# A change to a kernel

A Trainium2 kernel in raw Bass. Each change is traced through the code before it is run; then its result is given, and at the end why.

## The inputs

From the reference program:

~~~python
D_MODEL = 1024
BATCH = 1
SEQ = 2048
DEPTH = 1
CHUNK = 64
ROPE_THETA = 10000.0
A_HEADS = 8
A_KV_HEADS = 2
A_HEAD_DIM = 64
A_WINDOW = 128
A_WINDOW_CHUNKS = A_WINDOW // CHUNK
B_HEADS = 4
B_HEAD_DIM = 64
B_V_DIM = 2 * B_HEAD_DIM
Q_BLOCK = 128
N_GROUPS = 4
EXPERTS_PER_GROUP = 8
N_EXPERTS = N_GROUPS * EXPERTS_PER_GROUP
TOP_K = 2
EXPERT_FF = 512
ALPHA = (2.0 * DEPTH) ** 0.25
BETA = (8.0 * DEPTH) ** -0.25
LN_EPS = 1e-5
RMS_EPS = 1e-5
NEG_INF = -1e30
A_Q_W = A_HEADS * A_HEAD_DIM
A_KV_W = A_KV_HEADS * A_HEAD_DIM
B_QK_W = B_HEADS * 2 * B_HEAD_DIM
B_V_W = B_HEADS * B_V_DIM
GATE_W = 2 * D_MODEL
IN_SIZES = [A_Q_W, A_KV_W, A_KV_W, B_QK_W, B_QK_W, B_V_W, GATE_W]
IN_W = sum(IN_SIZES)
IN_SPLITS = [int(v) for v in np.cumsum(IN_SIZES[:-1])]
kernel_name = 'hybrid_swa_sink_diffattn_hmoe_deepnorm'
_drawn_inputs = setup_inputs
def setup_inputs(seed: int = 0) -> dict:
    key = jax.random.key(seed)
    ks = jax.random.split(key, 24)
    L, D = DEPTH, D_MODEL
    f32 = jnp.float32
    nrm = lambda k, shape, std: (jax.random.normal(k, shape, f32) * std)
    x = jax.random.normal(ks[0], (BATCH, SEQ, D), f32)
    offs = jax.random.randint(ks[1], (BATCH, 1), 0, 1024, dtype=jnp.int32)
    positions = (jnp.arange(SEQ, dtype=jnp.int32)[None, :] + offs).astype(jnp.int32)
    return {
        'x': x,
        'positions': positions,
        'w_in': nrm(ks[2], (L, D, IN_W), D ** -0.5),
        'b_gate': nrm(ks[3], (L, GATE_W), 0.02),
        'sinks': nrm(ks[4], (L, A_HEADS), 0.5),
        'lambda_q1': nrm(ks[5], (L, B_HEAD_DIM), 0.1),
        'lambda_k1': nrm(ks[6], (L, B_HEAD_DIM), 0.1),
        'lambda_q2': nrm(ks[7], (L, B_HEAD_DIM), 0.1),
        'lambda_k2': nrm(ks[8], (L, B_HEAD_DIM), 0.1),
        'subln_g': 1.0 + nrm(ks[9], (L, B_V_DIM), 0.02),
        'w_proj_a': nrm(ks[10], (L, A_Q_W, D), BETA * A_Q_W ** -0.5),
        'w_proj_b': nrm(ks[11], (L, B_V_W, D), BETA * B_V_W ** -0.5),
        'w_out': nrm(ks[12], (L, D, D), BETA * D ** -0.5),
        'ln1_g': 1.0 + nrm(ks[13], (L, D), 0.02),
        'ln1_b': nrm(ks[14], (L, D), 0.02),
        'w_group': nrm(ks[15], (L, D, N_GROUPS), D ** -0.5),
        'b_group': nrm(ks[16], (L, N_GROUPS), 0.01),
        'w_router': nrm(ks[17], (L, D, N_EXPERTS), D ** -0.5),
        'b_router': nrm(ks[18], (L, N_EXPERTS), 0.01),
        'w_gate_up': nrm(ks[19], (L, N_EXPERTS, D, 2 * EXPERT_FF), D ** -0.5),
        'w_down': nrm(ks[20], (L, N_EXPERTS, EXPERT_FF, D), BETA * EXPERT_FF ** -0.5),
        'ln2_g': 1.0 + nrm(ks[21], (L, D), 0.02),
        'ln2_b': nrm(ks[22], (L, D), 0.02),
    }
def setup_inputs(seed=0):
    import zlib
    import numpy as np
    out = dict(_drawn_inputs(seed))
    spreads = {}
    factors = {'b_gate': 8.0,
     'sinks': 200.0,
     'lambda_q1': 176.275,
     'lambda_k1': 3.495,
     'lambda_q2': 4.37,
     'lambda_k2': 5.533,
     'subln_g': 20.618,
     'b_group': 22.554,
     'b_router': 15.597,
     'ln2_g': 20.683,
     'ln2_b': 21.381,
     'w_proj_a': 4.61}
    for name, (base, spread) in spreads.items():
        noise = np.random.default_rng([zlib.crc32(name.encode()), seed]).standard_normal(out[name].shape)
        drawn = base * np.exp(spread * noise) if base else spread * noise
        out[name] = __import__('jax').numpy.asarray(drawn.astype(out[name].dtype))
    for name, factor in factors.items():
        out[name] = (out[name] * factor).astype(out[name].dtype)
    return out
~~~

## The kernel

This version passes the check below. Parts that the changes do not touch are left out, as marked.

~~~python
import math
from contextlib import ExitStack
import numpy as np
import concourse.bass as bass
from concourse import mybir
from concourse.alu_op_type import AluOpType as ALU
F32 = mybir.dt.float32
F32R = mybir.dt.float32r
I32 = mybir.dt.int32
ACT = mybir.ActivationFunctionType
AX = mybir.AxisListType
P = 128
SEQ = 2048
D = 1024
KD = D // P
NT = SEQ // P
# ... lines 17 to 20 left out
A_KV = 2
B_HEADS = 4
BV = 128
NG = 4
EPG = 8
NE = NG * EPG
# ... lines 27 to 35 left out
B_V = B_HEADS * BV
QKV = A_Q + 2 * A_K + 2 * B_QK + B_V
GATE = 2 * D
BANK = 512
GROUPS = [(0, 512, 0), (512, 128, 128), (768, 512, 0), (1280, 512, 0), (1792, 0, 512)]
NPIECE = 2 * B_QK // P
MAXT = (2 * SEQ) // P + NE - 1
class Phase:
    def __init__(self, nc, name):
        self.nc, self.name, self.ctx, self.used = nc, name, ExitStack(), []
# ... lines 46 to 54 left out
    def sb(self, name, shape, dt=F32):
        return self.ctx.enter_context(self.nc.sbuf_tensor(f"{self.name}_{name}", shape, dt))
    def ps(self, name, shape, dt=F32):
        return self.ctx.enter_context(self.nc.psum_tensor(f"{self.name}_{name}", shape, dt))
    def sem(self, name):
        self.used.append(self.nc.alloc_semaphore(f"{self.name}_{name}"))
        return self.used[-1]
# ... lines 62 to 65 left out
RAW = 4
# ... lines 67 to 94 left out
def project_phase(nc, x, w_in, positions, inv_freq, sinks, w_hi, w_lo, cos_t, sin_t, nsin_t, ident, xt_hi, xt_lo, qk_hi, qk_lo, v_hi, v_lo, oa,
# ... lines 96 to 107 left out
    with Phase(nc, "j") as ph:
# ... lines 109 to 131 left out
        ang, tmp, red, turns, counted = (buf.rearrange("p (t d) -> p t d", d=HALF) for buf in
                                         (by_cos[:, 0, :], by_cos[:, 1, :], *(t[:].rearrange("p t d -> p (t d)") for t in (sin_t, cos_t, nsin_t))))
# ... lines 134 to 138 left out
        pa = [ph.ps(f"pa{g}", [P, BANK]) for g in range(A_KV)]
# ... lines 140 to 146 left out
        stored, last_stored = ph.sem("stored"), ph.sem("last_stored")
# ... lines 148 to 191 left out
        def _(sp):
# ... lines 193 to 204 left out
            def load_w(j, q):
                ks_, cs, raw = part_of(j, q)
                if j:
                    sp.wait_ge(w_los[q], j)
                rows = slice(q * QK * P, (q + 1) * QK * P)
                sp.dma_start(raw, w_in[0, rows, cs].rearrange("(k p) n -> p k n", p=P)).then_inc(w_loaded[q], 16)
            def load_chunk0():
# ... lines 212 to 214 left out
                for half, src in ((0, qk_hi), (1, qk_lo)):
                    rows = slice(half * HD, (half + 1) * HD)
                    for dst, ksrc, piece in ((chunk0.q, src, 0), (chunk0.kh, qk_hi, B_HEADS), (chunk0.kl, qk_lo, B_HEADS)):
                        sp.dma_start(f(dst[rows]), ksrc[piece:piece + 1, :, 0:BANK].rearrange("a (m p) n -> p (a m) n", m=2)).then_inc(chunk0.qk_in, 16)
                for n, lam in enumerate(lambdas):
                    sp.dma_start(chunk0.lam[:, n, :], lam.to_broadcast([P, HD])).then_inc(chunk0.lam_in, 16)
                for n, src in enumerate((v_hi, v_lo)):
                    sp.dma_start(f(chunk0.v[:, :, n, :]), src[0:BANK // P, :, 0:BV].rearrange("t p n -> p t n")).then_inc(chunk0.v_in, 16)
                for k in range(RAW0):
                    sp.dma_start(chunk0.raw[:, k, :], w_in[0, k * P:(k + 1) * P, QKV:QKV + BANK]).then_inc(chunk0.raw_in, 16)
                sp.dma_start(f(chunk0.xh[:, 0, :]), xt_hi[0]).then_inc(chunk0.x_in, 16)
                sp.dma_start(f(chunk0.xl[:, 0, :]), xt_lo[0]).then_inc(chunk0.x_in, 16)
# ... lines 227 to 230 left out
            sp.dma_start(freq[:], inv_freq.to_broadcast([P, HALF])).then_inc(tables_in, 16)
# ... lines 232 to 239 left out
            with nc.allow_non_contiguous_dma("every other head's sink"):
                for s in range(2):
                    for c in range(2):
                        for g in range(A_KV):
                            sp.dma_start(sink[s * CHUNK:(s + 1) * CHUNK, g, 2 * c:2 * c + 2],
                                         sinks[:, g * GH + s:(g + 1) * GH:2].to_broadcast([CHUNK, 2])).then_inc(sink_in, 16)
# ... lines 246 to 267 left out
            sp.dma_start(v_hi[NT - 1], f(vh[:])).then_inc(last_stored, 16)
            sp.dma_start(v_lo[NT - 1], f(vl[:])).then_inc(last_stored, 16)
# ... lines 270 to 272 left out
            sp.wait_ge(last_stored, 64)
# ... lines 274 to 283 left out
        def _(pe):
            pe.sem_inc(transposed, 2)
            def group(t, u, j):
                first = isinstance(t, int) and t == 0
# ... lines 288 to 310 left out
            def turn(t, r, last_tile):
                n = 4 * t + r
                pe.wait_ge(rotated, n + 3)
                if r < 2 or last_tile:
                    pe.wait_ge(qk_lo_done, n + 2)
                elif r == 2:
                    after(pe, p_lo, 2 * t)
                else:
                    pe.wait_ge(qk_lo_done, n + 1)
                for c in range(GROUPS[ROT[r]][1] // P):
                    last = nc.tensor.transpose(pt_of(r, last_tile)[:, c * P:(c + 1) * P], by_cos[:, r % 2, c * P:(c + 1) * P], ident[:])
                last.then_inc(transposed, 1)
# ... lines 323 to 447 left out
        def _(act):
# ... lines 449 to 473 left out
            def tile(t, i, u, last):
                first = isinstance(t, int) and t == 0
# ... lines 476 to 553 left out
                act.dma_start(v_hi[bass.ds(t, 1)].rearrange("a p n -> p (a n)"), f(vh[:])).then_inc(stored, 16)
                act.dma_start(v_lo[bass.ds(t, 1)].rearrange("a p n -> p (a n)"), f(vl[:])).then_inc(stored, 16)
# ... lines 556 to 568 left out
        def _(dve):
# ... lines 570 to 577 left out
            def low_w(j):
                for q in range(SLOTS):
                    ks_, cs, raw = part_of(j, q)
                    dve.wait_ge(w_his, SLOTS * j + q + 1)
                    nc.vector.tensor_tensor(low_of(j, ks_), raw, f(high_of(j, ks_)), ALU.subtract).then_inc(w_los[q], 1)
# ... lines 583 to 620 left out
            def tile(t, i, u, last):
                first = isinstance(t, int) and t == 0
                def next_x(half):
                    low_x(t + 1, 1 - u, half)
                def rotate(r):
# ... lines 626 to 634 left out
                    src = bank[:, 0:w].rearrange("p (h s d) -> p h s d", h=n, s=2)
# ... lines 636 to 641 left out
                    done = nc.vector.tensor_tensor(out[:, :, 1, :], src[:, :, 0, :],
# ... lines 643 to 724 left out
            for n, out in enumerate((red, turns)):
# ... lines 726 to 738 left out
                if n == 0:
                    low_x(0, 0, 0)
                    low_x(0, 0, 1)
# ... lines 742 to 748 stand in the diff
    AHEAD = 3
    groups = [(i * P + P + BANK - 1) // BANK for i in range(NQ)]
    before = [sum(groups[:i]) for i in range(NQ + 1)]
    GB = before[NQ]
# ... lines 753 to 755 left out
    steps = [(i, g) for i in range(NQ) for g in range(groups[i])]
    first_step = before[:NQ]
# ... lines 758 to 795 left out
    with Phase(nc, "b") as ph:
# ... lines 797 to 808 left out
        g_out = ph.sb("g_out", [P, 2, BANK])
# ... lines 810 to 825 left out
        po = ph.ps("po", [P, 2 * BV])
        pg = ph.ps("pg", [P, BANK])
        g_raw_in, g_x_in, g_bias_in, g_stored = ph.sems("g_raw_in", RAW), ph.sems("g_x_in", 2), ph.sems("g_bias_in", 2), ph.sems("g_stored", 2)
# ... lines 829 to 831 left out
        scores, copied, biased, exped = ph.sem("scores"), ph.sem("copied"), ph.sem("biased"), ph.sem("exped")
        combined, turned, t_hi, t_lo = ph.sem("combined"), ph.sem("turned"), ph.sem("t_hi"), ph.sem("t_lo")
# ... lines 834 to 840 stand in the diff
            def part(src, h, piece, c):
                return src[h + piece:h + piece + 1, :, c * BANK:(c + 1) * BANK].rearrange("a (m p) n -> p (a m) n", m=MAPS)
            def load_q(h, c):
                if h:
                    sp.wait_ge(scores, SB * (h - 1) + MAPS * before[4 * c + 4])
                for half, src in ((0, qk_hi), (1, qk_lo)):
                    sp.dma_start(f(qs[c][half * HD:(half + 1) * HD]), part(src, h, 0, c)).then_inc(qk_loaded[c], 16)
            def load_k(h, c):
                if h:
                    sp.wait_ge(scores, SB * (h - 1) + MAPS * (before[NQ - 1] + c) + MAPS)
                for half in range(2):
                    rows = slice(half * HD, (half + 1) * HD)
                    sp.dma_start(f(kh[c][rows]), part(qk_hi, h, B_HEADS, c)).then_inc(qk_loaded[c], 16)
                    sp.dma_start(f(kl[c][rows]), part(qk_lo, h, B_HEADS, c)).then_inc(qk_loaded[c], 16)
            def load_v(h, c):
                if h:
                    sp.wait_ge(pv, GB * (h - 1) + before[NQ - 1] + c + 1)
                ts, vc = slice(4 * c, 4 * c + 4), slice(h * BV, (h + 1) * BV)
                sp.dma_start(f(vhl[c][:, :, 0, :]), v_hi[ts, :, vc].rearrange("t p n -> p t n")).then_inc(v_loaded[c], 16)
                sp.dma_start(f(vhl[c][:, :, 1, :]), v_lo[ts, :, vc].rearrange("t p n -> p t n")).then_inc(v_loaded[c], 16)
            def load_w(h, k):
                if KD * h + k >= RAW:
                    sp.wait_ge(g_w_lo, KD * h + k + 1 - RAW)
                at_w = QKV + h * BANK
                sp.dma_start(g_raw[:, k % RAW, :], w_in[0, k * P:(k + 1) * P, at_w:at_w + BANK]).then_inc(g_raw_in[k % RAW], 16)
            def load_x(h, t):
                if NT * h + t >= 2:
                    sp.wait_ge(g_product, NT * h + t - 1)
                sp.dma_start(f(g_xh[:, t % 2, :]), xt_hi[t]).then_inc(g_x_in[t % 2], 16)
                sp.dma_start(f(g_xl[:, t % 2, :]), xt_lo[t]).then_inc(g_x_in[t % 2], 16)
            def load_bias(h):
                if h >= 2:
                    sp.wait_ge(g_biased, NT * (h - 1))
                sp.dma_start(g_bias[:, h % 2, :], b_gate[:, h * BANK:(h + 1) * BANK].to_broadcast([P, BANK])).then_inc(g_bias_in[h % 2], 16)
# ... lines 875 to 883 left out
            for h in range(B_HEADS):
                for n in range(GB):
# ... lines 886 to 897 left out
                    if nxt < B_HEADS:
# ... lines 899 to 906 left out
                        for k in range(RAW, KD):
                            if n == split_at[k - RAW] + 1:
                                load_w(nxt, k)
                        if n in (37, 39):
                            load_v(nxt, (37, 39).index(n))
                    for u in ended_at[n]:
                        if u + 2 < NT:
                            load_x(h, u + 2)
                        elif nxt < B_HEADS and u + 2 == NT:
                            load_x(nxt, 0)
                if nxt < B_HEADS:
                    for k in range(RAW, KD):
                        if split_at[k - RAW] + 1 >= GB:
# ... lines 920 to 927 stand in the diff
            pool.wait_ge(mask_step, 1)
            nc.gpsimd.memset(mask_f[0:1, 0, 0:CHUNK], 1.0).then_inc(mask_step, 1)
            nc.gpsimd.memset(mask_f[0:1, 1, CHUNK:P], NEG).then_inc(mask_step, 1)
            for h in range(B_HEADS):
                for i in range(NQ):
                    k = NQ * h + i
# ... lines 934 to 937 left out
                    if k < NQ * B_HEADS - 1:
                        pool.wait_ge(added, k + 1)
                        pool.dma_start(ob[i * P:(i + 1) * P, h * BV:(h + 1) * BV], o[:, i % 2, :]).then_inc(stored[i % 2], 16)
            for u in range(2):
                pool.wait_ge(stored[u], 16 * ((NQ // 2) * B_HEADS - u))
        @block.tensor
        def _(pe):
            pe.wait_ge(mask_step, 4)
            def scores_of(h, i, g):
                ks = keys(i, g)
                diag = ks.stop == (i + 1) * P
                if i == 0 and h == 0:
                    pe.wait_ge(chunk0.qk_in, 96)
# ... lines 951 to 963 left out
            def turn(h, i, g):
                n = GB * h + before[i] + g
                pe.wait_ge(combined, n + 1)
                if n >= 2:
                    pe.wait_ge(t_lo, n - 1)
                ks = keys(i, g)
                for c in range(ks.start, ks.stop, P):
                    last = nc.tensor.transpose(pt[n % 2][:, c - ks.start:c - ks.start + P], at[:, n % 2, c - ks.start:c - ks.start + P], ident[:])
                last.then_inc(turned, 1)
            def gate(h, n, half):
                for u, q in gate_at.get((n, half), ()):
                    k, part = q // 3, q % 3
                    if q == 0:
                        if NT * h + u:
                            pe.wait_ge(g_x_in[u % 2], 32 * (NT // 2 * h + u // 2 + u % 2))
                        else:
                            pe.wait_ge(chunk0.x_in, 32)
# ... lines 981 to 991 left out
            def values_of(h, i, g):
# ... lines 993 to 995 left out
                if g == 0 and NQ * h + i:
                    pe.wait_ge(scaled, NQ * h + i)
                if i == 0 and h == 0:
                    pe.wait_ge(chunk0.v_in, 32)
# ... lines 1000 to 1027 left out
        def _(act):
            def exps(h, i, m):
                u, L = i % (AHEAD + 1), (i + 1) * P
                act.wait_ge(biased, NQ * h + i + 1)
# ... lines 1032 to 1044 left out
            def high_w(h, k):
# ... lines 1046 to 1049 left out
                if KD * h + k < RAW0:
                    act.wait_ge(chunk0.raw_in, 16 * RAW0)
                else:
                    act.wait_ge(g_raw_in[k % RAW], 16 * (KD // RAW * h + k // RAW + (k % RAW >= RAW0)))
                nc.scalar.activation(g_wh[:, k, :], g_raw[:, k % RAW, :], ACT.Copy).then_inc(g_w_hi, 1)
            def gate_out(h, u):
                t = NT * h + u
# ... lines 1057 to 1063 stand in the diff
            nc.scalar.activation(lam_exp[:], lam_sum[:], ACT.Exp).then_inc(lam_ready, 1)
            for h in range(B_HEADS):
                for n, (i, g) in enumerate(steps):
# ... lines 1067 to 1069 left out
                    elif n == 0 and h:
                        finish(h - 1, NQ - 1)
                    for k in range(KD):
                        if split_at[k] == n and h + 1 < B_HEADS:
# ... lines 1074 to 1076 left out
                    for more, j, m in exps_at[n]:
                        if h + more < B_HEADS:
# ... lines 1079 to 1081 left out
                    for u in ended_at[GB - 1] if n == 0 and h else ():
                        gate_out(h - 1, u)
            finish(B_HEADS - 1, NQ - 1)
# ... lines 1085 to 1091 stand in the diff
            nc.vector.tensor_copy(mask[:], mask_f[:]).then_inc(mask_step, 1)
            def lambda_sums():
                dve.wait_ge(chunk0.lam_in, 64)
                nc.vector.tensor_tensor(lam_prod[:], chunk0.lam[:, 0:4:2, :], chunk0.lam[:, 1:4:2, :], ALU.mult).then_inc(lam_step, 1)
# ... lines 1096 to 1114 left out
            def bias(h, i):
                u = i % (AHEAD + 1)
                dve.wait_ge(maxed, NQ * h + i + 1)
# ... lines 1118 to 1143 left out
            def low_w(h, k):
                dve.wait_ge(g_w_hi, KD * h + k + 1)
                nc.vector.tensor_tensor(g_wl[:, k, :], g_raw[:, k % RAW, :], f(g_wh[:, k, :]), ALU.subtract).then_inc(g_w_lo, 1)
            def gate_bias(h, u):
# ... lines 1148 to 1151 left out
                if t >= 2:
                    dve.wait_ge(g_stored[u % 2], 16 * (t // 2))
                nc.vector.tensor_tensor(g_out[:, u % 2, :], pg[:], g_bias[:, h % 2, :], ALU.add).then_inc(g_biased, 1)
# ... lines 1155 to 1166 left out
            for h in range(B_HEADS):
                for n, (i, g) in enumerate(steps):
# ... lines 1169 to 1187 left out
                    for more, j, c in combine_at[n]:
                        if h + more < B_HEADS:
                            combine(h + more, j, c)
                    made = [(h + more, j, c) for more, j, c in scores_at[n] if h + more < B_HEADS]
                    for block_of in made:
                        copies(*block_of)
                    ready = [(hh, j) for hh, j, c in made if c == groups[j] - 1]
                    for u in ended_in[n][0]:
# ... lines 1196 to 1202 stand in the diff
    NBATCH = NT // B
    FROM_DRAM = NT - 2
    with Phase(nc, "m") as ph:
        w_hi = ph.sb("w_hi", [P, len(w_slices), D], F32R)
        w_lo = ph.sb("w_lo", [P, len(w_slices), D], F32R)
        gt = ph.sb("gt", [P, 2, GATE])
        xin = ph.sb("xin", [P, 2, D])
        oin = ph.sb("oin", [P, 2, A_Q + B_V])
        abh, abl = ph.sb("abh", [P, D], F32R), ph.sb("abl", [P, D], F32R)
        mh, ml = ph.sb("mh", [P, D], F32R), ph.sb("ml", [P, D], F32R)
        pa = ph.sb("pa", [P, D])
        pb = ph.sb("pb", [P, D])
        y = ph.sb("y", [P, 2, D])
        gam = ph.sb("gam", [P, D])
        bet = ph.sb("bet", [P, D])
        sg = ph.sb("sg", [P, BV])
        eps, eps_x = ph.sb("eps", [P, 1]), ph.sb("eps_x", [P, 1])
# ... lines 1220 to 1222 left out
        sd, rs = ph.sb("sd", [P, 1]), ph.sb("rs", [P, 1])
# ... lines 1224 to 1228 left out
        vec_in, sg_in, vec_step = ph.sem("vec_in"), ph.sem("sg_in"), ph.sem("vec_step")
# ... lines 1230 to 1233 left out
        m_turned, m_hi, m_lo = ph.sem("m_turned"), ph.sem("m_hi"), ph.sem("m_lo")
        a_done, b_done, w_done = ph.sem("a_done"), ph.sem("b_done"), ph.sem("w_done")
        gated_a, gated_b, mixed, y_done = (ph.sem(n) for n in ("gated_a", "gated_b", "mixed", "y_done"))
        var_done, sd_done, centred, affine = (ph.sem(n) for n in ("var_done", "sd_done", "centred", "affine"))
        out_step, stored = ph.sem("out_step"), ph.sems("stored", 2)
# ... lines 1239 to 1244 stand in the diff
        raw = [xin[:, 0, :], xin[:, 1, :], y[:, 0, :], y[:, 1, :], gam[:], bet[:], gt[:, 1, 0:D], gt[:, 1, D:]]
        RS = len(raw) - 2
        slot_of = [n if n < len(raw) else (n - len(raw)) % RS for n in range(len(w_slices))]
        use_of = [slot_of[:n].count(slot_of[n]) for n in range(len(w_slices))]
        user_before = [max((m for m in range(n) if slot_of[m] == slot_of[n]), default=-1) for n in range(len(w_slices))]
# ... lines 1250 to 1253 left out
        lt = pa[0:2 * NL, :].rearrange("p (a n) -> p a n", a=2)
        plt, pl = psw[0:2 * NL, 0:BANK], psw[:, BANK:BANK + B * NL].rearrange("p (v n) -> p v n", v=B)
        def is_tile(t):
            return not isinstance(t, int) or 0 <= t < NT
# ... lines 1258 to 1263 stand in the diff
            for t in range(NT - 2, NT + 2):
                step(t, t // 2, t % 2)
        @block.sync
        def _(sp):
            def load_o(t, u):
                sp.dma_start(oin[:, u, 0:A_Q], oa[bass.ts(t, P), :]).then_inc(oin_in[u], 16)
                sp.dma_start(oin[:, u, A_Q:], ob[bass.ts(t, P), :]).then_inc(oin_in[u], 16)
            def load_g(t, u):
                sp.dma_start(gt[:, u, :], gates[bass.ts(t, P), :]).then_inc(gt_in[u], 16)
            def load_x(t, u):
                sp.dma_start(xin[:, u, :], x[0, bass.ts(t, P), :]).then_inc(xin_in[u], 16)
            def step(t, k, u):
                if is_tile(t + 2):
                    sp.wait_ge(ab_turned, t + 1)
                    load_o(t + 2, u)
                if is_tile(t - 1) and is_tile(t + 1):
                    sp.wait_ge(gated_b, t)
                    load_g(t + 1, 1 - u)
                if is_tile(t - 2) and is_tile(t):
                    sp.wait_ge(y_done, t - 1)
                    load_x(t, u)
            def load_w(n):
                w, k = w_slices[n]
                if user_before[n] >= 0:
# ... lines 1288 to 1315 stand in the diff
                elif r < len(land):
                    sp.wait_ge(gated_b, NT - 1 + (r - 2) // 2)
# ... lines 1318 to 1320 left out
                sp.dma_start(land[r % len(land)], x1[bass.ts(r, P), :]).then_inc(landed[r % len(land)], 16)
            def store(t):
# ... lines 1323 to 1326 left out
                sp.dma_start(x1[bass.ts(t, P), :], y[:, t % 2, :]).then_inc(stored[t % 2], 16)
                sp.dma_start(acc[bass.ts(t, P), :], y[:, t % 2, :]).then_inc(stored[t % 2], 16)
# ... lines 1329 to 1337 left out
        def _(pe):
            def turn(src, done, ks=range(KD)):
                for k in ks:
                    last = nc.tensor.transpose(pt[:, k * P:(k + 1) * P], src[:, k * P:(k + 1) * P], ident[:])
                last.then_inc(done, 1)
# ... lines 1343 to 1354 left out
            def turn_row(r):
                buf = turned_in[r % 3]
                if r < FROM_DRAM:
                    pe.wait_ge(landed[r % len(land)], 16 * (r // len(land) + 1))
                    src = land[r % len(land)]
                else:
# ... lines 1361 to 1364 left out
                    src = y[:, r % 2, :]
# ... lines 1366 to 1398 left out
            def step(t, k, u):
                first = isinstance(t, int) and t == 0
                if first:
# ... lines 1402 to 1408 stand in the diff
                    if is_tile(t - 1):
                        pe.wait_ge(gated_a, t)
                    if first:
                        part(psa, abh, abl, range(0, KA - 1), 0, 0, KA - 1, True)
                        pe.wait_ge(normed, 1)
                        turn(oin[:, 0, :], ab_turned, range(KA, KD))
                        part(psa, abh, abl, range(KA - 1, KA), 0, 0, KA - 1, True).then_inc(a_done, 1)
# ... lines 1416 to 1421 stand in the diff
                if isinstance(t, int) and t == NT:
                    turn_row(0)
                    turn_row(1)
                if is_tile(t - 1):
                    pe.wait_ge(m_lo, t)
                if is_tile(t + 1):
                    pe.wait_ge(normed, t + 2)
                    turn(oin[:, 1 - u, :], ab_turned)
                if isinstance(t, int) and t == NT:
                    pe.wait_ge(y_done, t - 1)
                    part(psw, mh, ml, range(0, KD // 2), KA + KB, 0, KD - 1)
                    turn_row(2)
                    part(psw, mh, ml, range(KD // 2, KD), KA + KB, 0, KD - 1).then_inc(w_done, 1)
                elif is_tile(t - 1):
                    if is_tile(t - 2):
                        pe.wait_ge(y_done, t - 1)
                    product(psw, mh, ml, range(KD), KA + KB, w_done, isinstance(t, int) and t == 1)
# ... lines 1439 to 1451 left out
        def _(act):
            for u in range(2):
                act.sem_inc(stored[u], 32)
            def root(t):
                act.wait_ge(squared, t + 1)
                nc.scalar.activation(rt[:], ss[:], ACT.Sqrt, bias=eps[:], scale=1.0 / BV).then_inc(rooted, 1)
# ... lines 1458 to 1463 left out
            def step(t, k, u):
                if is_tile(t - 1):
                    act.wait_ge(m_turned, t)
                    nc.scalar.activation(mh[:], pt[:], ACT.Copy).then_inc(m_hi, 1)
# ... lines 1468 to 1474 stand in the diff
                    nc.scalar.activation(sd[:], mv[:, 1:2], ACT.Sqrt, bias=eps_x[:]).then_inc(sd_done, 1)
# ... lines 1476 to 1482 stand in the diff
                    act.dma_start(x1[bass.ts(t - 2, P), :], y[:, u, :]).then_inc(stored[u], 16)
                    act.dma_start(acc[bass.ts(t - 2, P), :], y[:, u, :]).then_inc(stored[u], 16)
                if isinstance(t, int) and t == 1:
                    act.wait_ge(wr_in, 64)
                    nc.scalar.activation(wr_hl[:, :, 0:NL], wr, ACT.Copy).then_inc(wr_split, 1)
                if isinstance(t, int) and t == NT:
                    for r in range(5):
                        high_row(r)
            def high_row(r):
                act.wait_ge(r_turned, r + 1)
                i, at = r // B, slice(r % B * P, (r % B + 1) * P)
                nc.scalar.activation(th[:, i % 2, :, at], turned_in[r % 3][:].rearrange("p (c n) -> p c n", c=KD), ACT.Copy).then_inc(r_hi, 1)
# ... lines 1495 to 1504 stand in the diff
            act.wait_ge(ab_turned, 1)
            nc.scalar.activation(abh[:, A_Q:], pt[:, A_Q:], ACT.Copy).then_inc(ab_hi, 1)
            for n in range(KA, KA + KB):
                high_w(n)
            over_steps(act, step)
# ... lines 1510 to 1518 left out
        def _(pool):
            nc.gpsimd.memset(eps[:], EPS).then_inc(vec_step, 1)
            nc.gpsimd.memset(eps_x[:], EPS / (ALPHA * ALPHA)).then_inc(vec_step, 1)
            nc.gpsimd.memset(fold[:], 0.0).then_inc(fold_step, 1)
            for half in range(2):
# ... lines 1524 to 1532 stand in the diff
                    nc.gpsimd.tensor_tensor(y[:, u, :], y[:, u, :], bet[:], ALU.add).then_inc(affine, 1)
                if is_tile(t):
                    pool.wait_ge(gated_b, t + 1)
                    nc.gpsimd.tensor_tensor(pa[:], pa[:], pb[:], ALU.add).then_inc(mixed, 1)
            over_steps(pool, step)
        @block.vector
        def _(dve):
            def heads(ap):
                return ap.rearrange("p (h d) -> p h d", h=B_HEADS)
            def low_w(n):
                dve.wait_ge(w_his, n + 1)
# ... lines 1544 to 1560 stand in the diff
                nc.vector.tensor_tensor(heads(b), heads(b), ri[:].unsqueeze(2).to_broadcast([P, B_HEADS, BV]), ALU.mult).then_inc(rms_step, 1)
                dve.wait_ge(rms_step, 3 * t + 3)
                nc.vector.tensor_tensor(heads(b), heads(b), sg[:].unsqueeze(1).to_broadcast([P, B_HEADS, BV]), ALU.mult).then_inc(normed, 1)
# ... lines 1564 to 1566 left out
            def norm(t, k, u):
# ... lines 1568 to 1580 left out
                nc.vector.reciprocal(rs[:], sd[:]).then_inc(norm_step, 1)
                dve.wait_ge(norm_step, 2 * t + 2)
                if isinstance(t, int) and t == NT - 1:
                    dve.wait_ge(vec_in, 32)
                    nc.vector.scalar_tensor_tensor(y[:, u, :], y[:, u, :], mv[:, 0:1], gam[:], ALU.subtract, ALU.mult).then_inc(centred, 1)
                    dve.wait_ge(centred, NT)
                    nc.vector.scalar_tensor_tensor(y[:, u, :], y[:, u, :], rs[:], bet[:], ALU.mult, ALU.add).then_inc(last_affine, 1)
# ... lines 1588 to 1594 left out
            def read_logits(i):
                dve.wait_ge(folded, i + 1)
                nc.vector.tensor_tensor(lg[:, B * i:B * (i + 1), :], pl, br[:].unsqueeze(1).to_broadcast([P, B, NL]), ALU.add).then_inc(logits, 1)
            def step(t, k, u):
                if is_tile(t - 1):
                    dve.wait_ge(m_hi, t)
# ... lines 1601 to 1609 stand in the diff
                    dve.wait_ge(a_done, t + 1)
                    dve.wait_ge(gt_in[u], 16 * (k + 1))
                    nc.vector.scalar_tensor_tensor(pa[:], gt[:, u, 0:D], 1.0, psa[:], ALU.add, ALU.mult).then_inc(gated_a, 1)
# ... lines 1613 to 1624 stand in the diff
                    nc.vector.tensor_tensor(wr_hl[:, :, NL:], wr, f(wr_hl[:, :, 0:NL]), ALU.subtract).then_inc(wr_split, 1)
                if isinstance(t, int) and t == NT:
# ... lines 1627 to 1633 stand in the diff
            for n in range(KA, KA + KB):
                low_w(n)
            over_steps(dve, step)
# ... lines 1637 to 1643 left out
def route_phase(nc, lg, bounds, idx, weight, x1_pad, raw, load_raw):
    SLOTS = MAXT + 1
    with Phase(nc, "r") as ph:
# ... lines 1647 to 1668 left out
        cnt, cnt_f, tiles, first, ones32 = ph.sb("cnt", [P, NE], I32), *(ph.sb(n, [P, NE]) for n in ("cnt_f", "tiles", "first", "ones32"))
# ... lines 1670 to 1676 left out
        chain, exp_in, exp_out, counted, zeroed = (ph.sem(n) for n in ("chain", "exp_in", "exp_out", "counted", "zeroed"))
# ... lines 1678 to 1736 left out
        def _(dve):
            step = [0]
            def link(ins):
                step[0] += 1
                ins.then_inc(chain, 1)
                dve.wait_ge(chain, step[0])
# ... lines 1743 to 1754 left out
            tt(gexp[:], lg[:, :, 0:NG], over(gm[:], NG), ALU.subtract).then_inc(exp_in, 1)
# ... lines 1756 to 1803 left out
            for c in range(2):
                tt(here[:, c], count_f[:, 0:SLOTS].unsqueeze(1).to_broadcast([P, NT, SLOTS]),
                   slot_tile[:, c, :].unsqueeze(2).to_broadcast([P, NT, SLOTS]), ALU.is_equal).then_inc(in_tile, 1)
# ... lines 1807 to 1823 left out
def expert_phase(nc, ident, x1, idx, weight, bounds, raw, load_raw, acc, ln_g, ln_b, out):
# ... lines 1825 to 1832 left out
    with Phase(nc, "e") as ph:
# ... lines 1834 to 1846 left out
        py, px = ph.ps("py", [P, D]), ph.ps("px", [P, D])
# ... lines 1848 to 1856 left out
        ROWS = NS - 2
        z, gam, bet, junk = raw[:, 0:ROWS, :], raw[:, ROWS, :], raw[:, ROWS + 1, :], py[:]
        total, off, square, sd, rs = (ph.sb(n, [P, NT]) for n in ("total", "off", "square", "sd", "rs"))
        eps = ph.sb("eps", [P, 1])
        complete, vec_in, eps_set, loaded = ph.sem("complete"), ph.sem("vec_in"), ph.sem("eps_set"), ph.sems("loaded", ROWS)
        summed, averaged, squared, sd_done, inverted, times, finished, warmed = (
            ph.sem(n) for n in ("summed", "averaged", "squared", "sd_done", "inverted", "times", "finished", "warmed"))
# ... lines 1864 to 1867 left out
        def tiles(eng, e, least=0):
# ... lines 1869 to 1873 left out
        def wait_low(eng, e, s):
            eng.wait_ge(w_lo, NS * e + s + 1)
# ... lines 1876 to 1878 left out
        def _(sp):
# ... lines 1880 to 1883 left out
            def load(t):
                if t >= ROWS:
                    sp.wait_ge(out_stored[t % ROWS], 16)
                sp.dma_start(row(t), acc[t * P:(t + 1) * P, :]).then_inc(loaded[t % ROWS], 16)
# ... lines 1888 to 1891 left out
            for src, dst in ((ln_g, gam), (ln_b, bet)):
                sp.dma_start(dst, src.to_broadcast([P, D])).then_inc(vec_in, 16)
# ... lines 1894 to 1903 left out
        def _(pool):
# ... lines 1905 to 1935 left out
            pool.dma_start(acc[SEQ:, :], yo[:]).then_inc(added, 16)
# ... lines 1937 to 2003 left out
        def _(act):
# ... lines 2005 to 2068 left out
            def root(t):
                act.wait_ge(squared, t + 1)
                nc.scalar.activation(sd[:, t:t + 1], square[:, t:t + 1], ACT.Sqrt, bias=eps[:], scale=1.0 / D).then_inc(sd_done, 1)
            act.wait_ge(eps_set, 1)
            nc.scalar.activation(sd[:, 0:1], eps[:], ACT.Sqrt).then_inc(warmed, 1)
            act.wait_ge(warmed, 1)
# ... lines 2075 to 2081 left out
        def _(dve):
# ... lines 2083 to 2130 left out
            def scale(t):
                dve.wait_ge(sd_done, t + 1)
                nc.vector.reciprocal(rs[:, t:t + 1], sd[:, t:t + 1]).then_inc(inverted, 1)
                if t == 0:
                    dve.wait_ge(vec_in, 32)
                nc.vector.scalar_tensor_tensor(row(t), row(t), off[:, t:t + 1], gam, ALU.add, ALU.mult).then_inc(times, 1)
            def shift(t):
                dve.wait_ge(inverted, t + 1)
                dve.wait_ge(times, t + 1)
                nc.vector.scalar_tensor_tensor(row(t), row(t), rs[:, t:t + 1], bet, ALU.mult, ALU.add).then_inc(finished, 1)
            nc.vector.memset(eps[:], EPS / (ALPHA * ALPHA)).then_inc(eps_set, 1)
# ... lines 2142 to 2147 left out
def program(nc, a, out, phases=99):
    def dram(name, shape):
        return nc.dram_tensor(name, shape, F32, kind="Internal").ap()
    xt_hi, xt_lo = dram("xt_hi", (NT, P, D)), dram("xt_lo", (NT, P, D))
    qk_hi, qk_lo = dram("qk_hi", (NPIECE, P, SEQ)), dram("qk_lo", (NPIECE, P, SEQ))
    v_hi, v_lo = dram("v_hi", (NT, P, B_V)), dram("v_lo", (NT, P, B_V))
    gates = dram("gates", (SEQ, GATE))
    with ExitStack() as ctx:
        ident = ctx.enter_context(nc.sbuf_tensor("ident", [P, P], F32))
# ... lines 2157 to 2162 stand in the diff
                w_hi = ph.sb("w_hi", [P, KD, QKV - BANK], F32R)
                w_lo = ph.sb("w_lo", [P, KD, QKV - BANK], F32R)
# ... lines 2165 to 2175 stand in the diff
        weight = ctx.enter_context(nc.sbuf_tensor("weight", [P, MAXT + 1], F32))
        def load_raw(sp, raw, e, s):
            src, k = (a["w_gate_up"], s) if s < KD else (a["w_down"], s - KD)
            return sp.dma_start(raw[:, s, :], src[0, bass.ds(e, 1), k * P:(k + 1) * P, :].rearrange("a p n -> p (a n)"))
        with Phase(nc, "rw") as ph:
            raw = ph.sb("raw", [P, KD + FF // P, D])
            route_phase(nc, lg, bounds, idx, weight, x1[SEQ:, :], raw, load_raw)
            expert_phase(nc, ident, x1, idx, weight, bounds, raw, load_raw, acc, a["ln2_g"], a["ln2_b"], out)
# ... lines 2184 to 2201 left out
~~~

## The check

Each version is built for the chip and then run in the instruction-level simulator with its race detector on. The run must end, and the outputs must be finite and agree with the reference within bounds. A version can fail by a data race, a semaphore race, a deadlock, NaN or inf, wrong values, a read of memory that it has not written, or a refusal by the build. The simulator fills memory that was never written with NaN and refuses most reads of bytes that still belong to an earlier tile.

## Change 1, to the kernel above

~~~diff
--- before.py
+++ after.py
@@ -742,7 +742,7 @@
                     low_w(0)
                     low_w(1)
             over_tiles(dve, tile)
-def diff_attention_phase(nc, w_in, b_gate, xt_hi, xt_lo, gates, ident, qk_hi, qk_lo, v_hi, v_lo, ob, chunk0):
+def diff_attention_phase(nc, w_in, b_gate, xt_hi, xt_lo, gates, ident, qk_hi, qk_lo, v_hi, v_lo, ob, chunk0, tail):
     MAPS = 2
     NQ = SEQ // P
     NCH = SEQ // BANK
@@ -834,7 +834,6 @@
         pv, scaled, added, stored = ph.sem("pv"), ph.sem("scaled"), ph.sem("added"), ph.sems("stored", 2)
         lam_step, lam_ready, mask_step = ph.sem("lam_step"), ph.sem("lam_ready"), ph.sem("mask_step")
         maxed, inverted, coefed = ph.sem("maxed"), ph.sem("inverted"), ph.sem("coefed")
-        last_stored = ph.sem("last_stored")
         block = ph.block()
         @block.sync
         def _(sp):
@@ -920,8 +919,7 @@
                             load_w(nxt, k)
                     load_x(nxt, 1)
             sp.wait_ge(added, NQ * B_HEADS)
-            sp.dma_start(ob[SEQ - P:, B_V - BV:], o[:, (NQ - 1) % 2, :]).then_inc(last_stored, 16)
-            sp.wait_ge(last_stored, 16)
+            sp.dma_start(ob[SEQ - P:, B_V - BV:], o[:, (NQ - 1) % 2, :]).then_inc(tail, 16)
         @block.gpsimd
         def _(pool):
             nc.gpsimd.memset(mask_f[:], 0.0).then_inc(mask_step, 1)
@@ -1057,7 +1055,8 @@
                 act.wait_ge(g_biased, t + 1)
                 nc.scalar.activation(g_out[:, u % 2, :], g_out[:, u % 2, :], ACT.Tanh, scale=0.5).then_inc(g_done, 1)
                 act.wait_ge(g_done, t + 1)
-                act.dma_start(gates[u * P:(u + 1) * P, h * BANK:(h + 1) * BANK], g_out[:, u % 2, :]).then_inc(g_stored[u % 2], 16)
+                act.dma_start(gates[u * P:(u + 1) * P, h * BANK:(h + 1) * BANK], g_out[:, u % 2, :]).then_inc(
+                    tail if t == NT * B_HEADS - 1 else g_stored[u % 2], 16)
             for m in range(MAPS):
                 exps(0, 0, m)
             act.wait_ge(lam_step, 2)
@@ -1085,7 +1084,7 @@
             for u in ended_at[GB - 1]:
                 gate_out(B_HEADS - 1, u)
             for u in range(2):
-                act.wait_ge(g_stored[u], 16 * (NT // 2 * B_HEADS))
+                act.wait_ge(g_stored[u], 16 * (NT // 2 * B_HEADS - u))
         @block.vector
         def _(dve):
             dve.wait_ge(mask_step, 3)
@@ -1196,7 +1195,7 @@
                         gate_bias(h, u)
             for u in ended_in[GB - 1][1]:
                 gate_bias(B_HEADS - 1, u)
-def merge_phase(nc, ident, w_slices, oa, ob, gates, x, subln_g, ln_g, ln_b, x1, acc, w_group, b_group, w_router, b_router, lg):
+def merge_phase(nc, ident, tail, w_slices, oa, ob, gates, x, subln_g, ln_g, ln_b, x1, acc, w_group, b_group, w_router, b_router, lg):
     KA, KB = A_Q // P, B_V // P
     NL = NG + NE
     B = BANK // P
@@ -1239,6 +1238,8 @@
         last_affine = ph.sem("last_affine")
         wr_in, wr_split, fold_step = ph.sem("wr_in"), ph.sem("wr_split"), ph.sem("fold_step")
         raw_in, w_his, w_los = ph.sems("raw_in", 8), ph.sem("w_his"), ph.sem("w_los")
+        ph.used.append(tail)
+        warmed = ph.sem("warmed")
         landed, r_turned, r_hi, r_lo = ph.sems("landed", 6), ph.sem("r_turned"), ph.sem("r_hi"), ph.sem("r_lo")
         r_product, lt_done, folded, logits = ph.sem("r_product"), ph.sem("lt_done"), ph.sem("folded"), ph.sem("logits")
         block = ph.block()
@@ -1258,6 +1259,8 @@
         def over_steps(eng, step):
             step(0, 0, 0)
             step(1, 0, 1)
+            later_steps(eng, step)
+        def later_steps(eng, step):
             with eng.Fori(1, NT // 2 - 1) as i:
                 for u in range(2):
                     step(2 * i + u, i, u)
@@ -1288,28 +1291,30 @@
                     sp.wait_ge(w_los, user_before[n] + 1)
                 sp.dma_start(raw[slot_of[n]], w[0, k * P:(k + 1) * P, :]).then_inc(raw_in[slot_of[n]], 16)
             load_o(0, 0)
-            for n in range(KA):
+            load_w(0)
+            sp.dma_start(sg[:], subln_g.to_broadcast([P, BV])).then_inc(sg_in, 16)
+            for n in range(1, KA + KB):
                 load_w(n)
-            sp.dma_start(sg[:], subln_g.to_broadcast([P, BV])).then_inc(sg_in, 16)
-            for n in range(KA, KA + KB):
-                load_w(n)
+            load_o(1, 1)
             load_g(0, 0)
-            load_o(1, 1)
             for n in range(KA + KB, len(w_slices)):
                 load_w(n)
             sp.wait_ge(w_los, len(raw))
             load_g(1, 1)
+            sp.wait_ge(tail, 32)
+            step(0, 0, 0)
             sp.wait_ge(w_los, len(w_slices))
             load_x(0, 0)
-            load_x(1, 1)
-            for src, dst in ((ln_g, gam), (ln_b, bet)):
-                sp.dma_start(dst[:], src.to_broadcast([P, D])).then_inc(vec_in, 16)
             with nc.allow_non_contiguous_dma("short rows of the router's weights"):
                 sp.dma_start(wr[:, :, 0:NG], w_group[0].rearrange("(k p) n -> p k n", p=P)).then_inc(wr_in, 16)
                 sp.dma_start(wr[:, :, NG:], w_router[0].rearrange("(k p) n -> p k n", p=P)).then_inc(wr_in, 16)
             sp.dma_start(br[:, 0:NG], b_group.to_broadcast([P, NG])).then_inc(wr_in, 16)
             sp.dma_start(br[:, NG:], b_router.to_broadcast([P, NE])).then_inc(wr_in, 16)
-            over_steps(sp, step)
+            step(1, 0, 1)
+            load_x(1, 1)
+            for src, dst in ((ln_g, gam), (ln_b, bet)):
+                sp.dma_start(dst[:], src.to_broadcast([P, D])).then_inc(vec_in, 16)
+            later_steps(sp, step)
             def reload(r):
                 if r < 2:
                     sp.wait_ge(ab_turned, NT - 1 + r)
@@ -1402,7 +1407,8 @@
                     pe.wait_ge(first_lo, 1)
                 elif is_tile(t):
                     pe.wait_ge(ab_lo, t + 1)
-                if is_tile(t - 1):
+                second = isinstance(t, int) and t == 1
+                if is_tile(t - 1) and not second:
                     pe.wait_ge(mixed, t)
                     turn(pa, m_turned)
                 if is_tile(t):
@@ -1416,6 +1422,9 @@
                         pe.wait_ge(ab_lo, 1)
                     else:
                         product(psa, abh, abl, range(0, KA), 0, a_done)
+                    if second:
+                        pe.wait_ge(mixed, t)
+                        turn(pa, m_turned)
                     if is_tile(t - 1):
                         pe.wait_ge(gated_b, t)
                     product(psb, abh, abl, range(KA, KA + KB), 0, b_done, first)
@@ -1468,7 +1477,7 @@
                 if is_tile(t + 1):
                     root(t + 1)
                 if isinstance(t, int) and t == 0:
-                    for n in range(KA + KB, KA + KB + 6):
+                    for n in range(KA + KB, KA + KB + 4):
                         high_w(n)
                 if is_tile(t - 2):
                     act.wait_ge(var_done, t - 1)
@@ -1476,7 +1485,7 @@
                 if is_tile(t + 1):
                     high_ab(t + 1)
                 if isinstance(t, int) and t == 0:
-                    for n in range(KA + KB + 6, len(w_slices)):
+                    for n in range(KA + KB + 4, len(w_slices)):
                         high_w(n)
                 if is_tile(t - 2) and not (isinstance(t, int) and t >= NT):
                     act.wait_ge(affine, t - 1)
@@ -1495,10 +1504,12 @@
             def copy_logits(i):
                 act.wait_ge(r_product, i + 1)
                 nc.scalar.activation(lt[:, i % 2, :], plt, ACT.Copy).then_inc(lt_done, 1)
+            act.wait_ge(vec_step, 2)
+            nc.scalar.activation(sd[:], eps[:], ACT.Sqrt).then_inc(warmed, 1)
+            act.wait_ge(warmed, 1)
             act.wait_ge(first_turned, 1)
             nc.scalar.activation(abh[:, 0:A_Q], pt[:, 0:A_Q], ACT.Copy).then_inc(first_hi, 1)
             high_w(0)
-            act.wait_ge(vec_step, 2)
             root(0)
             for n in range(1, KA):
                 high_w(n)
@@ -1524,9 +1535,9 @@
                 pool.wait_ge(fold_step, half + 1)
                 nc.gpsimd.affine_select(out=fold[:], in_=fold[:], compare_op=ALU.not_equal, fill=1.0, base=-half * NL,
                                         pattern=[[-1, NL]], channel_multiplier=1).then_inc(fold_step, 1)
-            pool.wait_ge(vec_in, 32)
             def step(t, k, u):
                 if is_tile(t - 2) and not (isinstance(t, int) and t - 2 == NT - 1):
+                    pool.wait_ge(vec_in, 32)
                     pool.wait_ge(centred, t - 1)
                     nc.gpsimd.tensor_tensor(y[:, u, :], y[:, u, :], gam[:], ALU.mult).then_inc(out_step, 1)
                     pool.wait_ge(out_step, t - 1)
@@ -1544,17 +1555,19 @@
                 nc.vector.tensor_tensor(w_lo[:, n, :], raw[slot_of[n]], f(w_hi[:, n, :]), ALU.subtract).then_inc(w_los, 1)
             def rms(t, k, u):
                 b = oin[:, u, A_Q:]
+                first = isinstance(t, int) and t == 0
                 dve.wait_ge(oin_in[u], 32 * (k + 1))
                 nc.vector.tensor_tensor(pb[:, 0:B_V], b, b, ALU.mult).then_inc(rms_step, 1)
                 dve.wait_ge(rms_step, 3 * t + 1)
                 nc.vector.reduce_sum(ss[:], heads(pb[:, 0:B_V]), axis=AX.X).then_inc(squared, 1)
-                if isinstance(t, int) and t == 0:
+                if first:
                     dve.wait_ge(first_hi, 1)
                     nc.vector.tensor_tensor(abl[:, 0:A_Q], pt[:, 0:A_Q], f(abh[:, 0:A_Q]), ALU.subtract).then_inc(first_lo, 1)
                     low_w(0)
                     dve.wait_ge(sg_in, 16)
                     nc.vector.tensor_scalar(sg[:], sg[:], 1.0 - LAM_INIT, None, ALU.mult).then_inc(sg_scaled, 1)
                     dve.wait_ge(sg_scaled, 1)
+                    low_w(1)
                 dve.wait_ge(rooted, t + 1)
                 nc.vector.reciprocal(ri[:], rt[:]).then_inc(rms_step, 1)
                 dve.wait_ge(rms_step, 3 * t + 2)
@@ -1601,9 +1614,6 @@
                     nc.vector.tensor_tensor(ml[:], pt[:], f(mh[:]), ALU.subtract).then_inc(m_lo, 1)
                 if is_tile(t + 1):
                     rms(t + 1, k + u, 1 - u)
-                if isinstance(t, int) and t == 0:
-                    for n in range(KA + KB, KA + KB + 4):
-                        low_w(n)
                 if is_tile(t - 2):
                     norm(t - 2, k - 1, u)
                 if is_tile(t):
@@ -1613,12 +1623,12 @@
                     dve.wait_ge(b_done, t + 1)
                     nc.vector.scalar_tensor_tensor(pb[:], gt[:, u, D:], 1.0, psb[:], ALU.add, ALU.mult).then_inc(gated_b, 1)
                 if isinstance(t, int) and t == 0:
-                    for n in range(KA + KB + 4, KA + KB + 6):
+                    for n in range(KA + KB, KA + KB + 4):
                         low_w(n)
                 if is_tile(t + 1):
                     low_ab(t + 1)
                 if isinstance(t, int) and t == 0:
-                    for n in range(KA + KB + 6, len(w_slices)):
+                    for n in range(KA + KB + 4, len(w_slices)):
                         low_w(n)
                 if isinstance(t, int) and t == 1:
                     dve.wait_ge(wr_split, 1)
@@ -1627,7 +1637,7 @@
                     for r in range(3):
                         low_row(r)
             rms(0, 0, 0)
-            for n in range(1, KA):
+            for n in range(2, KA):
                 low_w(n)
             dve.wait_ge(ab_hi, 1)
             nc.vector.tensor_tensor(abl[:, A_Q:], pt[:, A_Q:], f(abh[:, A_Q:]), ALU.subtract).then_inc(ab_lo, 1)
@@ -2157,6 +2167,7 @@
         constants_phase(nc, ident, None)
         lambdas = [a["lambda_q1"], a["lambda_k1"], a["lambda_q2"], a["lambda_k2"]]
         oa, ob = dram("oa", (SEQ, A_Q)), dram("ob", (SEQ, B_V))
+        tail = nc.alloc_semaphore("tail")
         with Phase(nc, "jb") as both:
             chunk0 = Chunk0(both)
             with Phase(nc, "qkv") as ph:
@@ -2165,11 +2176,11 @@
                 cos_t, sin_t, nsin_t = (ph.sb(n, [P, NT, HALF]) for n in ("cos", "sin", "nsin"))
                 project_phase(nc, a["x"], a["w_in"], a["positions"], a["inv_freq"], a["sinks"], w_hi, w_lo, cos_t, sin_t, nsin_t, ident, xt_hi, xt_lo, qk_hi, qk_lo, v_hi, v_lo, oa,
                               lambdas, chunk0)
-            diff_attention_phase(nc, a["w_in"], a["b_gate"], xt_hi, xt_lo, gates, ident, qk_hi, qk_lo, v_hi, v_lo, ob, chunk0)
+            diff_attention_phase(nc, a["w_in"], a["b_gate"], xt_hi, xt_lo, gates, ident, qk_hi, qk_lo, v_hi, v_lo, ob, chunk0, tail)
         x1, acc = dram("x1", (SEQ + P, D)), dram("acc", (SEQ + P, D))
         lg = ctx.enter_context(nc.sbuf_tensor("lg", [P, NT, NG + NE], F32))
         w_slices = [(a[w], k) for w in ("w_proj_a", "w_proj_b", "w_out") for k in range(a[w].shape[1] // P)]
-        merge_phase(nc, ident, w_slices, oa, ob, gates, a["x"], a["subln_g"], a["ln1_g"], a["ln1_b"], x1, acc,
+        merge_phase(nc, ident, tail, w_slices, oa, ob, gates, a["x"], a["subln_g"], a["ln1_g"], a["ln1_b"], x1, acc,
                     a["w_group"], a["b_group"], a["w_router"], a["b_router"], lg)
         bounds = ctx.enter_context(nc.sbuf_tensor("bounds", [P, NE + 1], I32))
         idx = ctx.enter_context(nc.sbuf_tensor("idx", [P, MAXT + 1], I32))
~~~

### Trace

1. The hunks in order.
 - `diff_attention_phase` takes `tail` and drops its own `last_stored`.
 - SP: the last `ob` store (from `o[:, 1, :]`) increments `tail` and is no longer waited for.
 - ACT `gate_out`: the store with t == 63 increments `tail`, the others `g_stored[u % 2]`. The closing wait becomes 16 * (32 - u).
 - `merge_phase` takes `tail`, appends it to `ph.used`, and adds `warmed`. `over_steps` is split.
 - SP in merge: `load_o(1, 1)` moves earlier, `wait_ge(tail, 32)` is added, steps 0 and 1 are unrolled, and `load_x(1, 1)`, `gam` and `bet` move later.
 - PE: at t == 1, `turn(pa, m_turned)` moves after the `psa` product.
 - ACT: high parts are split 4 + 4, with an early Sqrt into `sd`.
 - Pool: the `vec_in` wait moves into `step`.
 - DVE: `low_w(1)` moves into `rms(0)`, and low parts 8..11 move after `gated_b`.
 - `program`: allocates `tail` and passes it on.

2. Counts of `g_stored`. NT * B_HEADS = 64 stores. Slot 0 gets 32 increments of 16. Slot 1 gets 31, because t = 63 (u = 15) goes to `tail`. The closing waits are 512 and 496, and both are reached. The reuse wait `16 * (t // 2)` at t = 63 asks 496 of slot 1, which its 31 earlier stores supply. Counts close.

3. Counts of `tail`. There are two DMAs, 16 each, one from SP and one from ACT. The only printed wait is `sp.wait_ge(tail, 32)`, the full sum, so partial increments of the two cannot satisfy it early. It is allocated before "jb" and is not in phase b's printed list of used semaphores. Merge adds it to its own list, and SP passes 32 before merge can end. No semaphore race shows.

4. DRAM readers of the two late stores. They write `ob[1920:2048, 384:512]` and `gates[1920:2048, 1536:2048]`. Before the wait, merge loads only `oin` and `gt` for tiles 0 and 1, rows 0..255. Earlier `ob` stores are drained by Pool's `16 * ((NQ // 2) * B_HEADS - u)`, and earlier gate stores by step 2's waits. Tile 15 is loaded after `tail` on the same SP stream. DRAM order closes.

5. SP order in merge, looking for a cycle. With 8 raw slots, n = 8..13 reuse slots 0..5 and n = 14, 15 reuse slots 0 and 1. So `load_w(14)` waits `w_los` >= 9 and `load_w(15)` waits 10. Slices 8 and 9 are lowered after `gated_b` of tile 0. That needs `gt[0]` and, for `rms(1)`, `oin[1]`; both are issued before n = 8. ACT makes high parts 8..11 after `root(1)` and before `high_ab(1)`; DVE does `rms(1)` before its low parts. The loads for 8..11 wait only `w_los` 1..4. No cycle. Slices 12..15 follow `low_ab(1)` on DVE and `high_ab(1)` on ACT, consistently.

6. Then `w_los` >= 8 frees `gt[1]` (slots 6 and 7) for `load_g(1, 1)`. SP `step(0)` waits `ab_turned` 1. `w_los` >= 16 frees `xin`, `gam` and `bet`. `step(1)` waits `ab_turned` 2 (PE in step 0) and `gated_b` 1, then loads `gt[0]`. Only after that come `load_x(1, 1)` and `vec_in`. Pool needs `vec_in` first at t = 2; its `mixed` for tiles 0 and 1 no longer waits on it. Closes.

7. PE at t = 1. `ab_lo` >= 2 precedes, so ACT and DVE are done with `pt` before `turn(pa)` overwrites it. `gated_a` >= 1 precedes the new `psa` product. `mixed` >= 1 needs `gated_b` of tile 0 only. DVE passes its step-1 `m_hi` wait only after the turn, so its second write of `pa` follows the transpose read. Closes.

8. `low_w(1)` inside `rms(0)` waits `w_his` 2. ACT does `high_w(0)`, `root(0)`, `high_w(1)`. `root(0)` waits `squared` 1, which DVE has already issued. Low order stays 0, 1, 2, 3, as the later loop starts at 2. Closes. The warm Sqrt reads `eps` after `vec_step` 2 and writes `sd`, a [P, 1] buffer; `warmed` is waited at once. Legal.

9. SBUF sources of the two late stores. `o` and `g_out` are phase-b tensors, and `with Phase(nc, "b")` ends while the two DMAs may still be reading `o[:, 1, :]` and `g_out[:, 1, :]`. Earlier, `wait_ge(last_stored, 16)` and the full `g_stored` count held the phase open; both holds are gone for these reads. Does anything order merge's writes to those bytes after them? The exit code of Phase is left out. A barrier between engines would not wait for these two DMAs: the Trainium skill (DMA page) gives the completion semaphore as the ordering a kernel author has, and says that neither the same engine nor the same queue replaces it.

10. Could the new tensors miss those bytes? Merge's large tensors: `w_hi` and `w_lo` are 16 slices of 4 KiB each, 128 KiB together; `gt` is 16 KiB; `xin`, `oin`, `abh`/`abl`, `mh`/`ml`, `pa`/`pb`, `y` and `gam`/`bet` are 8 KiB each, 56 KiB. That is 200 KiB of about 208 usable on the SBUF page, before `lg` and the small tensors, and it starts below phase b, since "jb" with `chunk0` has also ended. `g_out[:, 1, :]` is 2 KiB with further phase-b allocations after it. A miss needs a lucky placement; the exact addresses of `o` and `g_out` are left out.

11. Are any of these first writes held behind `tail`? `load_o(0, 0)`, every `load_w` (into `xin`, `y`, `gam`, `bet`, `gt[1]`) and `load_g(0, 0)` precede the wait on SP. `w_hi` and `w_lo` for all 16 slices hang on `raw_in`, `w_his` and `w_los`, and `abh`, `pa`, `pb` and `mh` of tile 0 on loads made before the wait. None hangs on `tail`. Only later reuse and small tensors, such as `br`, follow it. So almost everything merge lays over the old bytes may be written with no order against the two DMA reads.

12. Weighing. Counts, DRAM order, PSUM reuse and the reordered merge steps close. The open place is step 9: two DMA reads of freed phase-b SBUF, with the sole wait on `tail` standing after the writes that reuse that space. In time the reads may well finish first, but a detector that asks for an ordering should flag them. What could save the version is an unseen wait at the phase exit or a lucky placement. The forecast is a data race on `o` or `g_out` against merge's first loads or weight splits.

Verdict before the run: it fails with a data race (chance of passing: 36 in 100).

### Result

The version failed with a data race.

~~~text
RaceCondition: Single-core race (core 0)
WRITE(m_gam) without proper synchronization with prior op READ(b_g_out) that updates tail to 16, but this WRITE only waited on tail >= 0 since its last clear or decrement (1 increments before that are not counted). Both are SDMA packets (numbered per (queue, engine) ring, over the whole run, in the order their producers registered them): prior is packets on HWDGE queue of Activation (qActDynamicHW) engines 0,1,2,3,4,5,6,7,8,9,10,11,12,13,14,15 (#125 on engine 0); current is packets on HWDGE queue of SP (qSPDynamicHW) engines 0,1,2,3,4,5,6,7,8,9,10,11,12,13,14,15 (#450 on engine 0): different D [cut]
Prior Instruction I-9920 : ACT DMACopy wait:S[b_g_done]>=64 out=[dt.float32@gates_set+3933696:[[2048, 128], [1, 512]]] in=[dt.float32@b_g_out_set+512:[[1024, 128], [1, 512]]] queue=qActDynamicHW mode=Copy oob_is_err=True cce_op=AluOpType.bypass single_packet=False ant_dge_precooked=True  update:S[tail]+=16
Current Instruction I-12318 :  SP DMACopy out=[dt.float32@m_gam_set:[[1024, 128], [1, 1024]]] in=[dt.float32@w_proj_b_set:[[1024, 128], [1, 1024]]] queue=qSPDynamicHW mode=Copy oob_is_err=True cce_op=AluOpType.bypass single_packet=False ant_dge_precooked=True  update:S[m_raw_in4]+=16
~~~

## Trying a fix

Step 9 found the fault and step 11 its reach. The message, cut after "different D", names them: I-9920, the t = 63 gate store, reads `b_g_out` from element 512 and raises `tail`; I-12318, `load_w(4)`, writes `m_gam` having waited only `tail` >= 0. Both `tail` and `raw_in[4]` are DMA counts; only the wait's place is wrong.

~~~diff
--- before.py
+++ after.py
@@ -1295,4 +1295,6 @@
             sp.dma_start(sg[:], subln_g.to_broadcast([P, BV])).then_inc(sg_in, 16)
             for n in range(1, KA + KB):
+                if n == 4:
+                    sp.wait_ge(tail, 32)
                 load_w(n)
             load_o(1, 1)
@@ -1302,5 +1304,4 @@
             sp.wait_ge(w_los, len(raw))
             load_g(1, 1)
-            sp.wait_ge(tail, 32)
             step(0, 0, 0)
             sp.wait_ge(w_los, len(w_slices))
@@ -1529,4 +1530,5 @@
         @block.gpsimd
         def _(pool):
+            pool.wait_ge(tail, 32)
             nc.gpsimd.memset(eps[:], EPS).then_inc(vec_step, 1)
             nc.gpsimd.memset(eps_x[:], EPS / (ALPHA * ALPHA)).then_inc(vec_step, 1)
~~~

`load_w(4)` and `load_w(5)` now follow both late reads. Pool's wait also covers its memsets and, through `vec_step`, ACT's writes. The `o` read precedes later SP writes within each ring, which should cover the first loads and DVE's `pb`. Both counts come from DMAs already issued, so no cycle appears, and no space is added. The risk is an early write over `o` at an unseen address, or a fault behind this one. Chance of passing: 77 in 100.

The patched version passed the check.

The run confirms that the two waits remove the race on `gam`; the patched version was not run on a chip. The `SP` wait cures the reported pair. No run tested the `Pool` wait alone, and nothing shows that it is needed: through `vec_step` it also holds ACT's first copies, giving up that overlap. `load_o(0, 0)`, `load_w(0)` to `load_w(3)`, `sg` and DVE's first write of `pb` still stand before any `tail` wait; that they miss `g_out` rests on addresses not printed.

## Why change 1 failed

The DMA page of the Trainium skill gives the completion semaphore, at its full count, as the ordering a kernel author has. A store's source needs an order as well as its destination, since a later phase may reuse the source. Within one ring a later packet's write does come after an earlier packet's read, but the gate store is on the Activation queue and `load_w(4)` on the SP queue, so no ring orders this pair.

Before the change, ACT's closing wait asked 512 of both `g_stored` slots and SP waited for `last_stored`, so both reads had ended inside phase b. After it, `load_w(4)` has a `user_before` of -1 and waits for nothing.

On a chip a late read could store weights into `gates` (not run).

The trace in hindsight. The forecast of a data race was right. Step 9 decided it, by asking what holds merge's writes behind the late reads; step 11 then listed the `load_w` targets, `gam` included, as issued before the wait.

Both steps went too far for the `o` read. Within one ring, the order that a shared queue does not give is that of an access after an earlier write. The `o` read is on the SP queue, ahead of merge's SP loads, so within each ring their writes come after it, and work that waits for the full count of such a load comes after it too. Step 11's "no order against the two DMA reads" is therefore false for `o` against those writes; it holds for the `g_out` read.

Steps 9 and 10 rested on left-out lines: the phase exit, the addresses, and "further phase-b allocations after it", which is a guess. The result settles the doubts of step 12 for `g_out`: neither an unseen wait nor a lucky placement saved that read. It does not say whether the `o` read also overlapped a merge tensor.

To carry over. When the wait on a store's completion is moved from the end of one phase into the next, check the store's SBUF source as well as its DRAM destination: each write that can reuse the freed source must be ordered after the store's read.
